# A change to a kernel

A Trainium2 kernel in raw Bass. Each change is traced through the code before it is run; then its result is given, and at the end why.

## The inputs

From the reference program:

~~~python
D_MODEL = 1024
BATCH = 1
SEQ = 1024
DEPTH = 1
D_MIX = D_MODEL
RWKV_HEAD = 64
RWKV_HEADS = 8
RWKV_WIDTH = RWKV_HEADS * RWKV_HEAD
DECAY_LORA = 64
ICLR_LORA = 64
GATE_LORA = 128
MLA_HEADS = 8
MLA_NOPE = 64
MLA_ROPE = 32
MLA_V = 64
MLA_WIDTH = MLA_HEADS * MLA_V
Q_LORA = 384
KV_LORA = 256
ROPE_BASE = 10000.0
ATTN_BLOCK = 128
D_FF = 4 * D_MODEL
ALPHA = (2 * DEPTH) ** 0.25
BETA = (8 * DEPTH) ** -0.25
LN_EPS = 1e-5
RMS_EPS = 1e-6
GN_EPS = 64e-5
RWKV_SPLITS = [RWKV_WIDTH, RWKV_WIDTH, RWKV_WIDTH, DECAY_LORA, ICLR_LORA, GATE_LORA]
MLA_SPLITS = [Q_LORA, KV_LORA, MLA_ROPE]
RWKV_COLS = sum(RWKV_SPLITS)
MLA_COLS = sum(MLA_SPLITS)
IN_COLS = RWKV_COLS + MLA_COLS
kernel_name = "hymba_rwkv7_mla_deepnorm_layer"
_drawn_inputs = setup_inputs
def setup_inputs(seed: int = 0) -> dict:
    key = jax.random.key(seed)
    ks = jax.random.split(key, 26)
    f32 = jnp.float32
    nrm = lambda k, shape, s: jax.random.normal(k, shape, f32) * s
    L = DEPTH
    x = jax.random.normal(ks[0], (BATCH, SEQ, D_MODEL), f32)
    offset = jax.random.randint(ks[1], (BATCH, 1), 0, 4096, dtype=jnp.int32)
    positions = (offset + jnp.arange(SEQ, dtype=jnp.int32)[None, :]).astype(jnp.int32)
    return {
        "x": x,
        "positions": positions,
        "w_in": nrm(ks[2], (L, D_MODEL, IN_COLS), D_MODEL ** -0.5),
        "shift_mu": jax.random.uniform(ks[3], (L, RWKV_COLS), f32),
        "decay_w0": jax.random.uniform(ks[4], (L, RWKV_WIDTH), f32, -5.0, 1.0),
        "decay_w2": nrm(ks[5], (L, DECAY_LORA, RWKV_WIDTH), 0.1),
        "iclr_a0": nrm(ks[6], (L, RWKV_WIDTH), 0.5),
        "iclr_a2": nrm(ks[7], (L, ICLR_LORA, RWKV_WIDTH), 0.1),
        "gate_g2": nrm(ks[8], (L, GATE_LORA, RWKV_WIDTH), GATE_LORA ** -0.5),
        "k_k": 0.85 + nrm(ks[9], (L, RWKV_WIDTH), 0.05),
        "k_a": 1.0 + nrm(ks[10], (L, RWKV_WIDTH), 0.05),
        "r_k": nrm(ks[11], (L, RWKV_HEADS, RWKV_HEAD), 0.1),
        "lnx_g": 1.0 + nrm(ks[12], (L, RWKV_WIDTH), 0.1),
        "lnx_b": nrm(ks[13], (L, RWKV_WIDTH), 0.01),
        "q_norm_g": 1.0 + nrm(ks[14], (L, Q_LORA), 0.1),
        "w_uq": nrm(ks[15], (L, Q_LORA, MLA_HEADS * (MLA_NOPE + MLA_ROPE)), Q_LORA ** -0.5),
        "kv_norm_g": 1.0 + nrm(ks[16], (L, KV_LORA), 0.1),
        "w_ukv": nrm(ks[17], (L, KV_LORA, MLA_HEADS * (MLA_NOPE + MLA_V)), KV_LORA ** -0.5),
        "w_out": nrm(ks[18], (L, D_MIX, D_MODEL), BETA * D_MIX ** -0.5),
        "ln1_g": 1.0 + nrm(ks[19], (L, D_MODEL), 0.1),
        "ln1_b": nrm(ks[20], (L, D_MODEL), 0.01),
        "w_ffn1": nrm(ks[21], (L, D_MODEL, D_FF), D_MODEL ** -0.5),
        "w_ffn2": nrm(ks[22], (L, D_FF, D_MODEL), BETA * D_FF ** -0.5),
        "ln2_g": 1.0 + nrm(ks[23], (L, D_MODEL), 0.1),
        "ln2_b": nrm(ks[24], (L, D_MODEL), 0.01),
    }
def setup_inputs(seed=0):
    import zlib
    import numpy as np
    out = dict(_drawn_inputs(seed))
    spreads = {}
    factors = {'decay_w2': 5.632,
     'k_k': 61.592,
     'k_a': 17.667,
     'lnx_g': 8.275,
     'lnx_b': 64.0,
     'q_norm_g': 8.0,
     'kv_norm_g': 7.917,
     'ln1_b': 5.671,
     'ln2_b': 5.711}
    for name, (base, spread) in spreads.items():
        noise = np.random.default_rng([zlib.crc32(name.encode()), seed]).standard_normal(out[name].shape)
        drawn = base * np.exp(spread * noise) if base else spread * noise
        out[name] = __import__('jax').numpy.asarray(drawn.astype(out[name].dtype))
    for name, factor in factors.items():
        out[name] = (out[name] * factor).astype(out[name].dtype)
    return out
~~~

## The kernel

This version passes the check below. Parts that the changes do not touch are left out, as marked.

~~~python
from contextlib import ExitStack
import numpy as np
import concourse.bass as bass
from concourse import mybir
ALU = mybir.AluOpType
ACT = mybir.ActivationFunctionType
F32 = mybir.dt.float32
F32R = mybir.dt.float32r
I32 = mybir.dt.int32
AX_X = mybir.AxisListType.X
P = 128
D = 1024
S = 1024
KT = D // P
TT = S // P
HALF = 512
NH = 8
HD = 64
# ... lines 19 to 25 left out
DFF = 4096
# ... lines 27 to 60 left out
    def wait(self, n=None):
# ... lines 62 to 71 left out
    def at(self, name, kb, shape, dtype=F32):
        return self.nc.alloc_sbuf_tensor_at(name, shape, dtype, offset=BASE + int(kb * KB))
def sems(nc, ctx, *names):
    return [ctx.enter_context(nc.semaphore(n)) for n in names]
def project3(nc, outs, w_hi, w_lo, r_hi, r_lo, tiles):
    for kt in range(tiles):
# ... lines 78 to 96 left out
        last = nc.tensor.matmul(out[:, c, tt, :], square[:, tt * P:(tt + 1) * P], ones_block[:, 0:P:HD],
                                start=True, stop=True)
# ... lines 99 to 104 left out
def input_projection(nc, mem, k, t, x, w_in, positions):
    x_tok = mem.at("x_tok", 38 + 48, [P, TT, D])
    x_hi = mem.at("xT_hi", 118, [P, KT, S], F32R)
    x_lo = mem.at("xT_lo", 150, [P, KT, S], F32R)
# ... lines 109 to 111 left out
    hT, cols, ident, ps = k.hT, k.cols, k.ident, k.ps
# ... lines 113 to 120 left out
    dram = lambda name, shape: nc.dram_tensor(name, shape, F32, kind="Internal").ap()
# ... lines 122 to 146 left out
    LATENTS = ((T_CQ, QLT, C_QG, QL), (T_CKV, KVLT, C_KVG, KVL))
    Z, A_, W, X = 4, 6, 6, 4
    SUM_BANK = (0, 0, 2, 2)
# ... lines 150 to 159 left out
    sums = lambda c: ps[:, SUM_BANK[c], 0:RT * TT * 2].rearrange("p (c t h) -> p c t h", c=RT, t=TT)
# ... lines 161 to 164 left out
    with ExitStack() as ctx:
# ... lines 166 to 179 left out
        normed, latents_hi, latents_lo, up_in, up_hi = sems(
# ... lines 181 to 191 left out
        def _(sp):
# ... lines 193 to 260 left out
        def _(pe):
# ... lines 262 to 353 left out
        def _(act):
# ... lines 355 to 467 left out
        def _(dve):
# ... lines 469 to 530 left out
            def normalise(n):
                step.wait()
                tile0, tiles, gain, _ = LATENTS[n]
# ... lines 534 to 587 left out
            for g in range(2):
                cut = slice(g * HALF, (g + 1) * HALF)
# ... lines 590 to 620 left out
        def _(pool):
# ... lines 622 to 639 left out
def mla(nc, mem, k, t):
    input_projection(nc, mem, k, t, *k.layer_in)
    hT, ident, ones, ps = k.hT, k.ident, k.ones, k.ps
# ... lines 643 to 680 left out
    dram = lambda name, shape: nc.dram_tensor(name, shape, F32, kind="Internal").ap()
# ... lines 682 to 686 left out
    A, O = (0, 1), (6, 7)
# ... lines 688 to 705 left out
    STAGE = {name: (n % 2, n) for n, name in enumerate(STAGED)}
    def pieces(name):
        kind, i = name
        j, _ = STAGE[name]
        rows = ROPE if kind == "rope" else HD
        first = HD if kind == "rope" else 0
        heads = range(P // rows * i, P // rows * (i + 1))
        out = []
        for src, sets_, far in ((stage_hi[j], k_hi if kind == "key" else q_hi, 0),
                                (stage_lo[j], k_lo if kind == "key" else q_lo, 1)):
            for a, h in enumerate(heads):
                if h < SETS:
                    out.append((sets_[h][first:first + rows, :], src[rows * a:rows * a + rows, :]))
            left = [a for a, h in enumerate(heads) if h >= SETS]
            if left:
                dst = {"nope": nope_d, "rope": rope_d, "key": key_d}[kind][far]
                at = rows * heads[left[0]]
                n = rows * len(left)
                out.append((dst[at:at + n, :], src[P - n:P, :]))
        return out
# ... lines 726 to 728 left out
    def nth(what, b):
        names = [name for name, _ in TAKES]
        return sum(b in banks for _, banks in TAKES[:names.index(what)])
    with ExitStack() as ctx:
# ... lines 733 to 739 left out
        made = sems(nc, ctx, "b_made0", "b_made1", "b_made2")
# ... lines 741 to 753 left out
        def _(sp):
# ... lines 755 to 849 left out
        def _(pe):
# ... lines 851 to 864 left out
            def up(banks, w, i, first, tiles):
                cut = slice(i * P, (i + 1) * P)
# ... lines 867 to 1003 left out
        def _(act):
# ... lines 1005 to 1085 left out
        def _(dve):
# ... lines 1087 to 1115 left out
            def invert(h, n):
                cut = slice(P * n, P * (n + 1))
# ... lines 1118 to 1157 left out
        def _(pool):
# ... lines 1159 to 1179 left out
            def solve_steps(js):
                for j in js:
                    shape = [P, RT, j, SB - 1 - j]
                    part = outer[:, :, 0:j * (SB - 1 - j)].rearrange("p c (a b) -> p c a b", a=j)
# ... lines 1184 to 1205 left out
        at = tt % 4 * P
        last = nc.tensor.matmul(outs[tt // 4][:, at:at + P], wide[:, tt * P:(tt + 1) * P], ident[:], start=True, stop=True)
    return last
SB = 16
# ... lines 1210 to 1213 left out
def rwkv_chunks(nc, mem, k):
    ident, ps = k.ident, k.ps
    hT, cum, kk_all, beta, mask, merge = k.hT, k.cum_all, k.kk_all, k.beta_all, k.mask, k.own_merge
    at = [118.0]
# ... lines 1218 to 1233 left out
    inv_t, inv, low_t = ([first] + new(name, tile, copies=2)
# ... lines 1235 to 1239 left out
    prod = new("product", tile)
# ... lines 1241 to 1245 left out
    FIRST, LEVELS = 4, 2
# ... lines 1247 to 1253 left out
    with ExitStack() as ctx:
# ... lines 1255 to 1266 left out
        def _(sp):
            for n in range(4):
                part = slice(n * S // 4, (n + 1) * S // 4)
# ... lines 1270 to 1284 left out
        def _(pe):
# ... lines 1286 to 1411 left out
        def _(act):
# ... lines 1413 to 1456 left out
        def _(dve):
# ... lines 1458 to 1492 left out
            def invert_sums(n):
                part = slice(P * n, P * (n + 1))
                step.mark(V.reciprocal(k.att_sum[:, part], k.att_sum[:, part]))
            def last_head_split(n):
# ... lines 1497 to 1504 left out
                else:
                    src, part = slice(64 * (n - 2), 64 * (n - 1)), slice((n - 2) * HALF, (n - 1) * HALF)
# ... lines 1507 to 1535 left out
        def _(pool):
# ... lines 1537 to 1553 left out
def mix_ffn(nc, mem, k, t, out):
    ps, x1, ident = k.ps, k.x1, k.ident
    HK = KT // 2
    NU = DFF // (2 * P)
    NP = NU // 2
    LO, HI = slice(0, HALF), slice(HALF, S)
    dram = lambda name, shape: nc.dram_tensor(name, shape, F32, kind="Internal").ap()
    HIDDEN = ("h11", "h21", "h22", "s1", "s2", "s3", "s4")
    hid_d = {n: dram(f"hid_{n}", [P, NU, HALF]) for n in HIDDEN}
# ... lines 1563 to 1574 left out
    x_hi, x_lo = k.x1T_hi, k.x1T_lo
# ... lines 1576 to 1586 left out
    t_hi = {n: mem.at(f"t{n}_hi", 126 + 16 * (n - 2), [P, HK, HALF], F32R) for n in (2, 3, 4)}
    t_lo = {n: mem.at(f"t{n}_lo", 134 + 16 * (n - 2), [P, HK, HALF], F32R) for n in (2, 3, 4)}
    MOVING = {
# ... lines 1590 to 1597 left out
    STILL = {"p1": "a11", "p2": "a12", "p3": "s4", "p4": "a22", "p5": "s1", "p6": "s2", "p7": "s3"}
# ... lines 1599 to 1603 left out
    def quarters(kb, i, first=0):
        return landed[kb][:, i, first * HK:, :].rearrange("p (c k) m -> p c (k m)", k=HK)
# ... lines 1606 to 1610 left out
    def pieces(tag, *spec):
        made, where = [], {}
        for i, (names, raw, hi, lo) in enumerate(spec):
            shape = [P, len(names), HALF]
            if raw is None:
                raw = mem.at(f"w{tag}_{i}_raw", lo, shape)[:]
            made.append((raw, mem.at(f"w{tag}_{i}_hi", hi, shape, F32R), mem.at(f"w{tag}_{i}_lo", lo, shape, F32R)))
            where.update({n: (i, j) for j, n in enumerate(names)})
# ... lines 1619 to 1626 stand in the diff
                     (S12_, None, 46, 54), (S34_, None, 50, 58))
    third_set = pieces("2", (A12_, third[:, 0:2, :, :].rearrange("p c k m -> p c (k m)"), 190, 194),
                       (("a22",), third_a22[:].rearrange("p (c k) m -> p c (k m)", c=1), 182, 184),
                       (S12_, None, 198, 202), (S34_, None, 174, 178))
    wset = lambda u: (first_set, second_set, third_set)[u] if u < 3 else (even_set, odd_set)[u % 2]
    def raw_of(u, name):
        made, where = wset(u)
        i, j = where[name]
        return made[i][0][:, j, :]
    p1_sb = mem.at("p1_sb", 186, [P, HALF])
    u3_sb = mem.at("u3_sb", 66, [P, HALF])
    u2_sb = mem.at("u2_sb", 68, [P, HALF])
# ... lines 1639 to 1655 stand in the diff
    for r, (a, b, c, d) in enumerate(STAGE):
        pair = lambda name, kb, dt=F32: mem.at(f"stage{r}_{name}", kb, [P, 2, HALF], dt)
        stage.append({"a_raw": pair("a_raw", a), "a_lo": pair("a_lo", a, F32R), "a_hi": pair("a_hi", b, F32R),
                      "b_raw": pair("b_raw", c), "b_lo": pair("b_lo", c, F32R), "b_hi": pair("b_hi", d, F32R)})
# ... lines 1660 to 1664 left out
    u3_all = [mem.at(f"u3_all{h}", kb, [P, 2, HALF]) for h, kb in enumerate((90, 186))]
# ... lines 1666 to 1680 left out
    PAIR_BANK = ((6, 0), (2, 4))
    banks = lambda b, n: ps[:, b:b + n, :]
    with ExitStack() as ctx:
        x_in, rows_in, init, w_whi, w_split, mix_mm, mixed, var_done, sd_done, scaled, normed, last_normed = sems(
# ... lines 1685 to 1687 left out
        xlo_ready, xraw_done, xlow_hi, xlow_lo, x1_out = sems(
            nc, ctx, "f_xlow_ready", "f_xlow_raw", "f_xlow_hi", "f_xlow_lo", "f_x1_out")
        b12_ready, b22_ready, b12_hi, b12_lo, b22_hi, b22_lo, t1_made, t2_made, t3_made, t4_made, first_mm, relu0 = sems(
            nc, ctx, "f_b12_ready", "f_b22_ready", "f_b12_hi", "f_b12_lo", "f_b22_hi", "f_b22_lo", "f_t1_made",
            "f_t2_made", "f_t3_made", "f_t4_made", "f_first_mm", "f_relu0")
        t_split = {n: sems(nc, ctx, f"f_t{n}_hi", f"f_t{n}_lo") for n in (1, 2, 3, 4)}
        w1_in, hi_w, lo_w, sums_w, prod, copied, sums_c, hid_done, sums_h = sems(
            nc, ctx, "f_w1_in", "f_hi_w", "f_lo_w", "f_sums_w", "f_prod", "f_copied", "f_sums_c",
            "f_hid_done", "f_sums_h")
        spilled = {n: sems(nc, ctx, f"f_spilled_{n}")[0] for n in HIDDEN}
        stage_in = sems(nc, ctx, *(f"g_stage_in{r}" for r in range(RING)))
        slot_in, x_back, rows2_in, combined, hi2, lo2, step_mm, out_mm, copied2, read2, based, added2 = sems(
# ... lines 1700 to 1703 left out
            nc, ctx, "e_init", "e_dot_in", "e_dot_mm", "e_bonus", "e_sq", "e_var_mm", "e_root", "e_scaled", "e_wide",
            "e_spread", "e_gate_mm", "e_done")
# ... lines 1706 to 1712 stand in the diff
            xt = t["x"].rearrange("o (t p) d -> p (o t) d", p=P)
            sp.wait_ge(dot_in, RT)
            sp.dma_start(x1[:, 0:4, :], xt[:, 0:4, :]).then_inc(x_in, 16)
            for i in range(AHEAD, KT):
# ... lines 1717 to 1724 left out
            def load1(u):
                if u == 2:
                    sp.dma_start(third[:, 0:2, :, :].rearrange("p c k m -> p (c k) m"), t["w_ffn1"][u]).then_inc(w1_in, 16)
                    sp.dma_start(third[:, 2, :, :], t["w_ffn1"][u + NU][:, 0:HK, :]).then_inc(w1_in, 16)
                    sp.dma_start(third_a22[:], t["w_ffn1"][u + NU][:, HK:KT, :]).then_inc(w1_in, 16)
                    return
                for i in range(2):
                    sp.dma_start(landing(u)[:, i, :, :], t["w_ffn1"][u + NU * i]).then_inc(w1_in, 16)
# ... lines 1733 to 1739 stand in the diff
                r = q % RING
                if q >= RING:
                    sp.wait_ge(step_mm, q - RING + 1)
                sp.wait_ge(spilled[A_OF[i]], 16 * (2 * p + 2))
                sp.dma_start(stage[r]["a_raw"][:], hid_d[A_OF[i]][:, 2 * p:2 * p + 2, :]).then_inc(stage_in[r], 16)
                rows, cols = B_OF[i]
                src = t["w_ffn2"][rows * NP + p][:, :, (LO, HI)[cols]]
                dst = slot[:, p, :, :] if i == 0 and p >= 2 else stage[r]["b_raw"][:]
                sp.dma_start(dst, src).then_inc(stage_in[r], 16)
            sp.wait_ge(w_split, KT)
            load1(0)
            for tt in range(4):
                sp.wait_ge(normed, tt + 1)
                sp.dma_start(x1_d[:, tt, :], x1[:, tt, :]).then_inc(x1_out, 16)
            sp.wait_ge(xlo_ready, KT)
            sp.wait_ge(x1_out, 64)
            sp.wait_ge(lo_w, 1)
            load1(1)
            for tt in range(4, TT):
                if tt < TT - 1:
                    sp.wait_ge(normed, tt + 1)
# ... lines 1761 to 1784 stand in the diff
                    load2(2)
                spill(u - 1, *SUMS)
                spill(u, ("h22", hid_done, 1), ("h11", hid_done, 3))
                if u == NU - 1:
                    sp.wait_ge(prod, prods(u, "p2"))
# ... lines 1790 to 1796 stand in the diff
                        sp.wait_ge(spilled[n], 16 * NU)
                load2(q)
                if q == 5:
                    for p in range(2):
                        sp.dma_start(slot[:, p, :, :], t["w_ffn2"][p][:, :, LO]).then_inc(slot_in, 16)
# ... lines 1802 to 1804 left out
                if q == 20:
                    sp.wait_ge(hid_done, 4 * NU)
# ... lines 1807 to 1812 left out
            for h in range(2):
                sp.wait_ge(ready2, TT + h)
                sp.dma_start(out[0, tt * P:(tt + 1) * P, (LO, HI)[h]], xo[:, tt, (LO, HI)[h]]).then_inc(stored, 16)
            sp.wait_ge(stored, 16 * (TT + 1))
        @block.tensor
        def _(pe):
            def products(tt, kts):
                tok, bank = slice(tt * P, (tt + 1) * P), mix_bank(tt)
# ... lines 1821 to 1867 left out
            def turn_low(kts):
                for kt in kts:
# ... lines 1870 to 1872 left out
            def turn_high(kt):
                if kt >= 2:
                    pe.wait_ge(b12_hi, kt - 1)
# ... lines 1876 to 1888 stand in the diff
                i, j = where[STILL[name]]
                _, a_hi, a_lo = made[i]
                b_hi, b_lo = MOVING[name]
                cut = slice(kt * P, (kt + 1) * P)
                for n, (a, b) in enumerate(((a_hi, b_hi), (a_hi, b_lo), (a_lo, b_hi))):
                    last = nc.tensor.matmul(ps[:, bank_of(u, name), :], a[:, j, cut], b(kt), start=kt == 0 and n == 0,
                                            stop=kt == HK - 1 and n == 2)
                return last
            def whole(u, name):
                i, _ = wset(u)[1][STILL[name]]
                pe.wait_ge(lo_w, split_base(u) + i + 1)
                for kt in range(HK):
                    last = one(u, name, kt)
                last.then_inc(prod, 1)
# ... lines 1903 to 1938 left out
            products(2, W_ORDER[4:]).then_inc(mix_mm, 1)
            gate(1, 2)
            spreading(1, 2)
            pe.wait_ge(mixed, 2)
# ... lines 1943 to 1945 left out
            products(3, W_ORDER[4:]).then_inc(mix_mm, 1)
            pe.wait_ge(gn_done, 2 * RT)
            pe.wait_ge(yr_lo_done, 2 * RT)
            for tt in range(4, TT - 1):
                if tt == TT - 2:
                    pe.wait_ge(mixed, 5)
                products(tt, W_ORDER).then_inc(mix_mm, 1)
            pe.wait_ge(mixed, 6)
            pe.wait_ge(normed, 4)
            turn_low(range(4))
            products(TT - 1, W_ORDER[:4])
            turn_low(range(4, KT))
# ... lines 1958 to 2004 stand in the diff
                i, p = divmod(q, NP)
                s = stage[q % RING]
                bank = PAIR_BANK[i % 2][tt // 2] + tt % 2
                tok = slice(tt * P, (tt + 1) * P)
                for n, (a, b) in enumerate((("a_hi", "b_hi"), ("a_hi", "b_lo"), ("a_lo", "b_hi"))):
                    last = nc.tensor.matmul(ps[:, bank, :], s[a][:, j, tok], s[b][:, j, :],
# ... lines 2011 to 2017 stand in the diff
                if p == 0:
                    pe.wait_ge(*BEFORE[i])
# ... lines 2020 to 2032 left out
        def _(act):
            A = nc.scalar.activation
            COPY = ACT.Copy
            def w_high(u, i):
                raw, hi, _ = wset(u)[0][i]
                A(hi[:], raw, COPY).then_inc(hi_w, 1)
# ... lines 2039 to 2096 left out
            act.wait_ge(w1_in, 32)
            w_high(0, 0)
            w_high(0, 1)
            for tt in range(2, TT - 1):
                root(tt)
            for kt in range(KT):
                act.wait_ge(xlo_ready, kt + 1)
                A(xt_raw[:, kt, :], ps[:, kt % 4, :], COPY).then_inc(xraw_done, 1)
                A(x_hi[:, kt, LO], ps[:, kt % 4, :], COPY).then_inc(xlow_hi, 1)
# ... lines 2106 to 2111 stand in the diff
                A(t_hi[4][:, kt, :], ps[:, b12_bank(kt), :], COPY).then_inc(b12_hi, 1)
                act.wait_ge(b22_ready, kt + 1)
                A(x_hi[:, HK + kt, HI], ps[:, b22_bank(kt), :], COPY).then_inc(b22_hi, 1)
            def high_t(n, kt):
                made = {1: t1_made, 2: t2_made, 3: t3_made, 4: t4_made}[n]
                src = {1: b12_raw[:, kt, :], 2: xt_raw[:, kt, :], 3: t3_raw[:, kt, :], 4: xt_raw[:, HK + kt, :]}[n]
                dst = x_hi[:, kt, HI] if n == 1 else t_hi[n][:, kt, :]
                act.wait_ge(made, kt + 1)
# ... lines 2120 to 2148 stand in the diff
                act.wait_ge(stage_in[q % RING], 32 * (q // RING + 1))
                A(s["a_hi"][:], s["a_raw"][:], COPY).then_inc(hi2, 1)
                if i in COMBINED:
# ... lines 2152 to 2174 stand in the diff
                        high2(q)
            def root2(tt):
                act.wait_ge(var2, LAST_TILES.index(tt) + 1)
                A(sd2[:, tt:tt + 1], mean_var2[:, tt, 1:2], ACT.Sqrt, bias=eps[:]).then_inc(root2_done, 1)
            def keep(i):
                dst = (p1_all, p5_all)[i]
                act.wait_ge(step_mm, NP * (i + 1))
                for h in range(2):
                    A(dst[:, 2 * h:2 * h + 2, :], banks(PAIR_BANK[i][h], 2), COPY).then_inc(copied2, 1)
# ... lines 2184 to 2194 left out
        def _(dve):
# ... lines 2196 to 2198 left out
            def w_low(u, i):
                raw, hi, lo = wset(u)[0][i]
                dve.wait_ge(hi_w, split_base(u) + i + 1)
                V.tensor_tensor(lo[:], raw, hi[:].bitcast(F32), ALU.subtract).then_inc(lo_w, 1)
# ... lines 2203 to 2262 left out
            def mix_in(tt):
                dve.wait_ge(x_in, 16 if tt < 4 else 32)
                dve.wait_ge(mix_mm, tt + 1)
                bank = mix_bank(tt)
# ... lines 2267 to 2284 left out
            for tt in range(2, TT):
                if tt == TT - 1:
                    for kt in range(KT):
                        dve.wait_ge(xraw_done, kt + 1)
                        dve.wait_ge(xlow_hi, kt + 1)
                        V.tensor_tensor(x_lo[:, kt, LO], xt_raw[:, kt, :], x_hi[:, kt, LO].bitcast(F32), ALU.subtract)\
                            .then_inc(xlow_lo, 1)
# ... lines 2292 to 2296 left out
                if tt == 3:
                    w_low(0, 0)
                    w_low(0, 1)
            last, tt = x1[:, TT - 1, :], slice(TT - 1, TT)
            dve.wait_ge(sd_done, TT)
            step.mark(V.reciprocal(sd1[:, tt], sd1[:, tt]))
            dve.wait_ge(rows_in, 32)
            step.mark(V.scalar_tensor_tensor(last, last, mean_var1[:, TT - 1, 0:1], gain1[:], ALU.subtract, ALU.mult))
# ... lines 2305 to 2310 stand in the diff
                    .then_inc(b12_lo, 1)
                dve.wait_ge(b22_hi, kt + 1)
                V.tensor_tensor(x_lo[:, HK + kt, HI], ps[:, b22_bank(kt), :], x_hi[:, HK + kt, HI].bitcast(F32), ALU.subtract)\
                    .then_inc(b22_lo, 1)
                V.tensor_tensor(t3_raw[:, kt, :], ps[:, b22_bank(kt), :], b12_raw[:, kt, :], ALU.subtract).then_inc(t3_made, 1)
            def low_t(n, kt):
                src = {1: b12_raw[:, kt, :], 2: xt_raw[:, kt, :], 3: t3_raw[:, kt, :], 4: xt_raw[:, HK + kt, :]}[n]
                hi, lo = (x_hi[:, kt, HI], x_lo[:, kt, HI]) if n == 1 else (t_hi[n][:, kt, :], t_lo[n][:, kt, :])
                dve.wait_ge(t_split[n][0], kt + 1)
                if n == 3:
                    dve.wait_ge(t2_made, kt + 1)
# ... lines 2322 to 2341 stand in the diff
                dve.wait_ge(hi2, 2 * q + h + 1)
                if h == 0:
                    V.tensor_tensor(s["a_lo"][:], s["a_raw"][:], s["a_hi"][:].bitcast(F32), ALU.subtract).then_inc(lo2, 1)
# ... lines 2345 to 2370 stand in the diff
                settle(u, 1)
                added(u, "p7", u3_sb[:], u2_sb[:])
                if nxt < NU:
                    w_low(nxt, 3)
                settle(u, 2)
                dve.wait_ge(sums_h, 4 * u)
                dve.wait_ge(spilled["h22"], 16 * u)
                added(u, "p5", hid["h22"][:], u3_sb[:])
                added(u, "p5", hid["h12"][:], u2_sb[:])
# ... lines 2380 to 2388 left out
                dve.wait_ge(spilled["h11"], 16 * u)
# ... lines 2390 to 2399 left out
            def read(i):
                dve.wait_ge(step_mm, NP * (i + 1))
                bank = PAIR_BANK[i % 2]
# ... lines 2403 to 2421 left out
            def base(n):
                dve.wait_ge(read2, 4)
                for h in range(2):
                    if n < 2:
                        at, part = xo[:, 4 + 2 * h:6 + 2 * h, (HI, LO)[n]], u3_all[h][:]
                    else:
                        at, part = xo[:, 2 * h:2 * h + 2, LO], p1_all[:, 2 * h:2 * h + 2, :]
# ... lines 2429 to 2444 left out
            for q in range(2, STEPS):
# ... lines 2446 to 2451 left out
                if q in STATS_AT:
                    tt = LAST_TILES[STATS_AT.index(q)]
                    dve.wait_ge(added2, 2)
                    dve.wait_ge(read2, 6)
# ... lines 2456 to 2463 left out
            for tt in range(4):
# ... lines 2465 to 2469 left out
                finish(tt, (slice(0, D),) if tt < 3 else (LO, HI))
        @block.gpsimd
        def _(pool):
            G = nc.gpsimd
            step = k.pool_steps.on(pool)
            def sums(u):
# ... lines 2476 to 2493 stand in the diff
                pool.wait_ge(scaled, tt + 1)
# ... lines 2495 to 2502 stand in the diff
                pool.wait_ge(t3_made, kt + 1)
                pool.wait_ge(b12_lo, kt + 1)
                G.tensor_tensor(b12_raw[:, kt, :], b12_raw[:, kt, :], b11, ALU.subtract).then_inc(t1_made, 1)
                pool.wait_ge(t1_made, kt + 1)
                G.tensor_tensor(b11, t3_raw[:, kt, :], b11, ALU.add).then_inc(t2_made, 1)
            for kt in range(HK):
# ... lines 2509 to 2527 stand in the diff
                s, at = stage[q % RING]["b_raw"][:], slot[:, p, :, :]
                pool.wait_ge(stage_in[q % RING], 32 * (q // RING + 1))
# ... lines 2530 to 2537 left out
            def add(i):
                first, kept, ready = {3: (4, (p5_all,), (based, 0)), 5: (0, (u2_all, p5_all), (read2, 6))}[i]
                for h in range(2):
                    pool.wait_ge(ready[0], ready[1] + h + 1)
                    at = xo[:, first + 2 * h:first + 2 * h + 2, HI]
                    for part in kept:
                        if part is p5_all and len(kept) > 1:
                            pool.wait_ge(added2, 3 + 2 * h)
                        G.tensor_tensor(at, at, part[:, 2 * h:2 * h + 2, :], ALU.add).then_inc(added2, 1)
# ... lines 2547 to 2554 left out
    mem = Memory(nc)
# ... lines 2556 to 2591 left out
        k.ps = ctx.enter_context(nc.psum_tensor("banks", [P, 8, HALF], F32))
# ... lines 2593 to 2605 left out
    last = np.concatenate([np.zeros((D, HD), np.float32), pe, pe[:, swap]], axis=1)
# ... lines 2607 to 2650 left out
~~~

## The check

Each version is built for the chip and then run in the instruction-level simulator with its race detector on. The run must end, and the outputs must be finite and agree with the reference within bounds. A version can fail by a data race, a semaphore race, a deadlock, NaN or inf, wrong values, a read of memory that it has not written, or a refusal by the build. The simulator fills memory that was never written with NaN and refuses most reads of bytes that still belong to an earlier tile.

## Change 1, to the kernel above

~~~diff
--- before.py
+++ after.py
@@ -1619,8 +1619,7 @@
         return made, where
     A12_, S12_, S34_ = ("a11", "a12"), ("s1", "s2"), ("s3", "s4")
     first_set = pieces("0", (A12_, quarters(190, 0), 198, 190), (("a21", "a22"), quarters(190, 1), 202, 194))
-    second_set = pieces("1", (A12_, quarters(46, 0), 42, 38), (("s2", "s4"), quarters(46, 0), 54, 46),
-                        (("s3", "a22"), quarters(46, 1), 58, 50), (("s1",), None, 62, 188))
+    second_set = pieces("1", (A12_, quarters(46, 0), 42, 46), (("a21", "a22"), quarters(46, 1), 38, 50))
     even_set = pieces("e", (A12_, quarters(70, 0), 190, 194), (("a22",), quarters(70, 1, 1), 182, 184),
                       (S12_, None, 198, 202), (S34_, None, 174, 178))
     odd_set = pieces("o", (A12_, quarters(70, 0), 42, 38), (("a22",), quarters(70, 1, 1), 62, 64),
@@ -1639,17 +1638,22 @@
     hid = {n: mem.at(f"tile_{n}", 78 + 2 * i, [P, HALF])
            for i, n in enumerate(("h11", "h12", "h21", "h22", "s1", "s2", "s3", "s4"))}
     ORDER = ("p1", "p5", "p6", "p7", "p3", "p2", "p4")
-    order = lambda u: ("p1", "p2", "p3", "p7", "p5", "p6", "p4") if u == 1 else ORDER
+    PLAIN = 2
     BANKS = (4, 5, 6, 7, 0, 1, 2, 3)
     READ = {"p1": 1, "p6": 1, "p7": 2, "p5": 4, "p3": 5, "p2": 6, "p4": 7}
-    FIRST = ("h11", "h21", "h12", "h22")
-    nth = lambda u, name: 7 * (u - 1) + order(u).index(name)
+    nth = lambda u, name: 7 * (u - PLAIN) + ORDER.index(name)
     bank_of = lambda u, name: BANKS[nth(u, name) % 8]
     b12_bank = lambda kt: 4 + 2 * (kt % 2)
     b22_bank = lambda kt: 5 + 2 * (kt % 2)
-    first_relu = [mem.at(f"first_relu{i}", kb, [P, HALF]) for i, kb in enumerate((174, 176, 70, 72))]
+    RELU = {(u, f"h{i + 1}{h + 1}"): 4 * h + 2 * u + i for u in range(PLAIN) for h in range(2) for i in range(2)}
+    first_relu = [mem.at(f"first_relu{i}", kb, [P, HALF]) for i, kb in enumerate((54, 56, 58, 60, 62, 188, 54, 56))]
+    S_NAMES = ("s1", "s2", "s3", "s4")
+    def hidden(u, name):
+        if u < PLAIN and name[0] == "h":
+            return first_relu[RELU[u, name]]
+        return hid[("h11", "h12", "h21", "h22")[S_NAMES.index(name)]] if u == 0 else hid[name]
     landed_by = lambda u: 32 * (u + 1) + (16 if u >= 2 else 0)
-    split_base = lambda u: 0 if u == 0 else 4 * u - 2
+    split_base = lambda u: 2 * u if u < 2 else 4 * u - 4
     RING = 6
     STAGE = ((190, 194, 198, 202), (174, 178, 182, 70), (6, 10, 14, 18), (22, 26, 30, 34), (38, 42, 46, 50), (74, 78, 82, 86))
     stage = []
@@ -1706,7 +1710,7 @@
         yr_hi_done, yr_lo_done = sems(nc, ctx, "e_yr_hi", "e_yr_lo")
         block = ctx.enter_context(nc.Block())
         half = (LO, HI)
-        prods = lambda u, name: 7 * (u - 1) + order(u).index(name) + 1
+        prods = lambda u, name: nth(u, name) + 1
         T_ALL = HK
         @block.sync
         def _(sp):
@@ -1733,7 +1737,7 @@
             def spill(u, *which):
                 for name, done, count in which:
                     sp.wait_ge(done, 4 * u + count)
-                    sp.dma_start(hid_d[name][:, u, :], hid[name][:]).then_inc(spilled[name], 16)
+                    sp.dma_start(hid_d[name][:, u, :], hidden(u, name)[:]).then_inc(spilled[name], 16)
             SUMS = (("s1", sums_h, 1), ("s3", sums_h, 2), ("s2", sums_h, 3), ("s4", sums_h, 4))
             def load2(q):
                 i, p = divmod(q, NP)
@@ -1761,24 +1765,28 @@
                 else:
                     sp.wait_ge(last_normed, 1)
                 sp.dma_start(x1_d[:, tt, :], x1[:, tt, :]).then_inc(x1_out, 16)
-            sp.wait_ge(sums_w, 4)
             sp.wait_ge(b12_ready, HK)
             sp.wait_ge(b22_ready, HK)
             sp.wait_ge(x1_out, 16 * TT)
             load1(2)
-            spill(0, ("h22", hid_done, 1), ("h11", hid_done, 3), ("h21", hid_done, 4))
-            for u in range(1, NU):
+            for done in t_split[1]:
+                sp.wait_ge(done, T_ALL)
+            sp.wait_ge(sums_w, 1)
+            sp.wait_ge(hi_w, split_base(2) + 1)
+            load1(3)
+            HIDS = (("h22", hid_done, 1), ("h11", hid_done, 3), ("h21", hid_done, 4))
+            spill(0, *HIDS)
+            spill(0, *SUMS)
+            spill(1, *HIDS)
+            for u in range(PLAIN, NU):
                 if u < NU - 2:
-                    if u == 1:
-                        sp.wait_ge(hid_done, 4)
-                        sp.wait_ge(t_split[1][1], T_ALL)
                     sp.wait_ge(lo_w, split_base(u + 1) + 2)
-                    sp.wait_ge(sums_w, 4 * (u + 1))
+                    sp.wait_ge(sums_w, 4 * u)
                     load1(u + 2)
                 if u == NU - 1:
-                    sp.wait_ge(prod, 7 * (NU - 2))
+                    sp.wait_ge(prod, 7 * (NU - 1 - PLAIN))
                     sp.wait_ge(lo_w, split_base(NU))
-                    sp.wait_ge(sums_w, 4 * (NU - 1))
+                    sp.wait_ge(sums_w, 4 * (NU - PLAIN))
                     load2(0)
                     load2(1)
                     sp.wait_ge(prod, prods(u, "p5"))
@@ -1790,7 +1798,7 @@
                     load2(3)
                 spill(u, ("h21", hid_done, 4))
             spill(NU - 1, *SUMS)
-            sp.wait_ge(prod, 7 * (NU - 1))
+            sp.wait_ge(prod, 7 * (NU - PLAIN))
             for q in range(4, STEPS):
                 if q == 5:
                     for n in HIDDEN:
@@ -1876,13 +1884,18 @@
                     pe.wait_ge(t3_made, kt - 1)
                 turn(b12_bank(kt), 4, kt).then_inc(b12_ready, 1)
                 turn(b22_bank(kt), 4, HK + kt).then_inc(b22_ready, 1)
-            def first(i, kt, b_hi, b_lo, bank):
-                made, _ = first_set
-                _, a_hi, a_lo = made[i]
-                j, cut = kt // HK, slice(kt % HK * P, (kt % HK + 1) * P)
-                for n, (a, b) in enumerate(((a_hi, b_hi), (a_hi, b_lo), (a_lo, b_hi))):
-                    last = nc.tensor.matmul(ps[:, bank, :], a[:, j, cut], b, start=kt == 0 and n == 0,
-                                            stop=kt == KT - 1 and n == 2)
+            def plain(u, i, cut, kts):
+                if cut == LO:
+                    right = lambda kt: (x_hi[:, kt, LO], x_lo[:, kt, LO])
+                else:
+                    right = lambda kt: (t_hi[4][:, kt, :], t_lo[4][:, kt, :]) if kt < HK else (x_hi[:, kt, HI], x_lo[:, kt, HI])
+                _, a_hi, a_lo = (first_set, second_set)[u][0][i]
+                for kt in kts:
+                    b_hi, b_lo = right(kt)
+                    j, at = kt // HK, slice(kt % HK * P, (kt % HK + 1) * P)
+                    for n, (a, b) in enumerate(((a_hi, b_hi), (a_hi, b_lo), (a_lo, b_hi))):
+                        last = nc.tensor.matmul(ps[:, 2 * u + i, :], a[:, j, at], b, start=kt == 0 and n == 0,
+                                                stop=kt == KT - 1 and n == 2)
                 return last
             def one(u, name, kt):
                 made, where = wset(u)
@@ -1958,47 +1971,39 @@
             products(TT - 1, W_ORDER[4:]).then_inc(mix_mm, 1)
             pe.wait_ge(lo_w, 2)
             pe.wait_ge(xlow_hi, HK + 2)
-            for part in range(2):
-                pe.wait_ge(xlow_lo, HK * (part + 1))
+            pe.wait_ge(xlow_lo, HK)
+            for i in range(2):
+                plain(0, i, LO, range(HK))
+            pe.wait_ge(mixed, TT)
+            pe.wait_ge(normed, TT - 1)
+            pe.wait_ge(last_normed, 1)
+            turn_high(0)
+            turn_high(1)
+            pe.wait_ge(xlow_lo, KT)
+            for i in range(2):
+                plain(0, i, LO, range(HK, KT)).then_inc(first_mm, 1)
+            for i in range(2):
+                turn_high(2 + i)
+                pe.wait_ge(lo_w, 3 + i)
+                plain(1, i, LO, range(KT)).then_inc(first_mm, 1)
+            pe.wait_ge(b12_lo, HK)
+            pe.wait_ge(b22_lo, HK)
+            for u in range(PLAIN):
                 for i in range(2):
-                    for kt in range(HK * part, HK * (part + 1)):
-                        last = first(i, kt, x_hi[:, kt, LO], x_lo[:, kt, LO], i)
-                    if part:
-                        last.then_inc(first_mm, 1)
-                if not part:
-                    pe.wait_ge(mixed, TT)
-                    pe.wait_ge(normed, TT - 1)
-                    pe.wait_ge(last_normed, 1)
-                    for kt in range(2):
-                        turn_high(kt)
-            for kt in range(HK):
-                pe.wait_ge(b12_lo, kt + 1)
-                pe.wait_ge(b22_lo, kt + 1)
-                for i in range(2):
-                    for n, part in enumerate((kt, HK + kt)):
-                        b_hi, b_lo = (t_hi[4][:, kt, :], t_lo[4][:, kt, :]) if n == 0 else (x_hi[:, part, HI], x_lo[:, part, HI])
-                        made, _ = first_set
-                        _, a_hi, a_lo = made[i]
-                        cut = slice(kt * P, (kt + 1) * P)
-                        for m, (a, b) in enumerate(((a_hi, b_hi), (a_hi, b_lo), (a_lo, b_hi))):
-                            last = nc.tensor.matmul(ps[:, 2 + i, :], a[:, n, cut], b, start=kt == 0 and n == 0 and m == 0,
-                                                    stop=kt == HK - 1 and n == 1 and m == 2)
-                    if kt == HK - 1:
-                        last.then_inc(first_mm, 1)
-                if kt + 2 < HK:
-                    turn_high(kt + 2)
+                    pe.wait_ge(relu0, 2 * u + i + 1)
+                    plain(u, i, HI, range(KT)).then_inc(first_mm, 1)
             BUILT = {"p7": t_split[3][1], "p5": t_split[1][1], "p6": t_split[2][1], "p4": t_split[4][1]}
-            for u in range(1, NU):
-                for name in order(u):
+            for u in range(PLAIN, NU):
+                for name in ORDER:
                     n = nth(u, name)
                     if n == 0:
                         pe.wait_ge(t3_made, HK)
                     elif 4 <= n < 8:
-                        pe.wait_ge(relu0, n - 3)
+                        pe.wait_ge(relu0, n + 1)
                     elif n >= 8:
                         before, j = divmod(n - 8, 7)
-                        pe.wait_ge(sums_c, 7 * before + READ[order(before + 1)[j]])
-                    if u == 1 and name in BUILT:
+                        pe.wait_ge(sums_c, 7 * before + READ[ORDER[j]])
+                    if u == PLAIN and name in BUILT:
                         pe.wait_ge(BUILT[name], T_ALL)
                     whole(u, name)
             def pair(q, j, tt):
@@ -2011,7 +2016,7 @@
                                             start=p == 0 and j == 0 and n == 0,
                                             stop=p == NP - 1 and j == 1 and n == 2)
                 return last
-            BEFORE = ((sums_c, 7 * (NU - 2) + 4), (sums_c, 7 * (NU - 1)), (copied2, 2), (copied2, 4), (read2, 2), (read2, 4),
+            BEFORE = ((sums_c, 7 * (NU - 1 - PLAIN) + 4), (sums_c, 7 * (NU - PLAIN)), (copied2, 2), (copied2, 4), (read2, 2), (read2, 4),
                       (read2, 6))
             for q in range(LAST):
                 i, p = divmod(q, NP)
@@ -2106,6 +2111,7 @@
             root(TT - 1)
             act.wait_ge(w1_in, 64)
             w_high(1, 0)
+            w_high(1, 1)
             def second_half(kt):
                 act.wait_ge(b12_ready, kt + 1)
                 A(b12_raw[:, kt, :], ps[:, b12_bank(kt), :], COPY)
@@ -2120,29 +2126,34 @@
                 A(dst, src, COPY).then_inc(t_split[n][0], 1)
             def first_part(i):
                 act.wait_ge(first_mm, i + 1)
-                if i >= 2:
-                    act.wait_ge(t_split[1][1], T_ALL)
-                A(first_relu[i][:], ps[:, i, :], ACT.Relu).then_inc(relu0, 1)
-            second_half(0)
-            second_half(1)
+                if i >= 6:
+                    act.wait_ge(sums_h, 4)
+                    act.wait_ge(spilled[("h11", "h21")[i - 6]], 16)
+                A(first_relu[i][:], ps[:, i % 4, :], ACT.Relu).then_inc(relu0, 1)
+            for kt in range(HK):
+                second_half(kt)
+            act.wait_ge(x1_out, 16 * TT)
             first_part(0)
             first_part(1)
-            second_half(2)
-            second_half(3)
             for kt in range(HK):
                 high_t(3, kt)
-            act.wait_ge(x1_out, 16 * TT)
-            act.wait_ge(sums_w, 4)
-            for i in (1, 2, 3):
-                w_high(1, i)
+            first_part(2)
+            first_part(3)
             for kt in range(HK):
                 high_t(1, kt)
                 high_t(2, kt)
-            act.wait_ge(first_mm, 4)
+            first_part(4)
+            first_part(5)
+            act.wait_ge(w1_in, landed_by(2))
+            w_high(2, 0)
+            w_high(2, 1)
+            act.wait_ge(sums_w, 4)
+            w_high(2, 2)
+            w_high(2, 3)
+            first_part(6)
+            first_part(7)
             for kt in range(HK):
                 high_t(4, kt)
-            first_part(2)
-            first_part(3)
             def high2(q):
                 i, p = divmod(q, NP)
                 s = stage[q % RING]
@@ -2152,23 +2163,21 @@
                     act.wait_ge(combined, COMBINED.index(i) * NP + p + 1)
                 src = slot[:, p, :, :] if i in (1, 2) or (i == 0 and p >= 2) else s["b_raw"][:]
                 A(s["b_hi"][:], src, COPY).then_inc(hi2, 1)
-            for u in range(1, NU):
+            for u in range(PLAIN, NU):
                 nxt = u + 1
                 if nxt < NU:
                     act.wait_ge(w1_in, landed_by(nxt))
-                    if nxt > 2:
-                        act.wait_ge(prod, 7 * (nxt - 2))
+                    if nxt > 3:
+                        act.wait_ge(prod, 7 * (nxt - 3))
                     w_high(nxt, 0)
-                if u > 1:
-                    act.wait_ge(sums_c, 7 * (u - 2) + 6)
+                if u > PLAIN:
+                    act.wait_ge(sums_c, 7 * (u - 3) + 6)
                 act.wait_ge(prod, prods(u, "p1"))
                 A(p1_sb[:], ps[:, bank_of(u, "p1"), :], COPY).then_inc(copied, 1)
                 if nxt < NU:
                     w_high(nxt, 1)
-                    act.wait_ge(sums_w, 4 * nxt)
+                    act.wait_ge(sums_w, 4 * (nxt - 1))
                     w_high(nxt, 2)
-                    if nxt == 2:
-                        act.wait_ge(hid_done, 4)
                     w_high(nxt, 3)
                 else:
                     for q in range(4):
@@ -2305,6 +2314,7 @@
             step.wait()
             V.scalar_tensor_tensor(last, last, sd1[:, tt], bias1[:], ALU.mult, ALU.add).then_inc(last_normed, 1)
             w_low(1, 0)
+            w_low(1, 1)
             def second_half(kt):
                 dve.wait_ge(b12_hi, kt + 1)
                 V.tensor_tensor(t_lo[4][:, kt, :], b12_raw[:, kt, :], t_hi[4][:, kt, :].bitcast(F32), ALU.subtract)\
@@ -2322,20 +2332,29 @@
                 V.tensor_tensor(lo, src, hi.bitcast(F32), ALU.subtract).then_inc(t_split[n][1], 1)
             for kt in range(HK):
                 second_half(kt)
-            for i in (1, 2, 3):
-                w_low(1, i)
-            dve.wait_ge(first_mm, 4)
-            for n in (3, 1, 2, 4):
+            for n in (3, 1, 2):
                 for kt in range(HK):
                     low_t(n, kt)
+            def first_squares(u):
+                for name in ("h22", "h12", "h11", "h21"):
+                    i = RELU[u, name]
+                    dve.wait_ge(relu0, i + 1)
+                    V.tensor_tensor(first_relu[i][:], first_relu[i][:], first_relu[i][:], ALU.mult).then_inc(hid_done, 1)
+            first_squares(0)
             w_low(2, 0)
+            dve.wait_ge(sums_w, 1)
+            for i in (1, 2, 3):
+                w_low(2, i)
+            first_squares(1)
+            for kt in range(HK):
+                low_t(4, kt)
             def squared(name):
                 V.scalar_tensor_tensor(hid[name][:], hid[name][:], 0.0, hid[name][:], ALU.max, ALU.mult).then_inc(hid_done, 1)
             def added(u, name, dst, part):
                 dve.wait_ge(prod, prods(u, name))
                 V.tensor_tensor(dst, ps[:, bank_of(u, name), :], part, ALU.add).then_inc(sums_c, 1)
             def settle(u, n):
-                dve.wait_ge(sums_c, 7 * (u - 1) + n)
+                dve.wait_ge(sums_c, 7 * (u - PLAIN) + n)
             def low2(q, h):
                 i, p = divmod(q, NP)
                 s = stage[q % RING]
@@ -2345,26 +2364,17 @@
                     return
                 src = slot[:, p, :, :] if i in (1, 2) or (i == 0 and p >= 2) else s["b_raw"][:]
                 V.tensor_tensor(s["b_lo"][:], src, s["b_hi"][:].bitcast(F32), ALU.subtract).then_inc(lo2, 1)
-            dve.wait_ge(t_split[4][1], T_ALL)
-            dve.wait_ge(t_split[4][0], T_ALL)
-            for name in ("h22", "h12", "h11", "h21"):
-                i = FIRST.index(name)
-                dve.wait_ge(relu0, i + 1)
-                V.tensor_tensor(hid[name][:], first_relu[i][:], first_relu[i][:], ALU.mult).then_inc(hid_done, 1)
-            dve.wait_ge(x1_out, 16 * TT)
-            for u in range(1, NU):
+            for u in range(PLAIN, NU):
                 nxt = u + 1
                 if nxt < NU:
-                    if u > 1:
-                        w_low(nxt, 0)
-                    else:
-                        dve.wait_ge(sums_w, 5)
+                    w_low(nxt, 0)
                     w_low(nxt, 1)
-                if u == 1:
-                    dve.wait_ge(sums_w, 8)
-                    dve.wait_ge(hid_done, 4)
+                if u == PLAIN:
+                    dve.wait_ge(sums_w, 4)
+                    for name in S_NAMES:
+                        dve.wait_ge(spilled[name], 16)
                 settle(u, 0)
-                dve.wait_ge(copied, u)
+                dve.wait_ge(copied, u - 1)
                 added(u, "p6", u2_sb[:], p1_sb[:])
                 if nxt < NU:
                     w_low(nxt, 2)
@@ -2476,18 +2486,20 @@
                 a11, a12, a21, a22 = (block_of(u, n) for n in ("a11", "a12", "a21", "a22"))
                 s1, s2, s3, s4 = (raw_of(u, n) for n in ("s1", "s2", "s3", "s4"))
                 if u == 2:
-                    pool.wait_ge(first_mm, 4)
-                elif u > 2:
-                    pool.wait_ge(prod, 7 * (u - 2))
+                    pool.wait_ge(first_mm, 6)
+                elif u == 3:
+                    pool.wait_ge(first_mm, 8)
+                    for name in ("h11", "h21", "h22"):
+                        pool.wait_ge(spilled[name], 32)
+                else:
+                    pool.wait_ge(prod, 7 * (u - 3))
                 pool.wait_ge(w1_in, landed_by(u))
                 G.tensor_tensor(s1, a21, a22, ALU.add).then_inc(sums_w, 1)
-                pool.wait_ge(sums_w, 4 * (u - 1) + 1)
+                pool.wait_ge(sums_w, 4 * (u - 2) + 1)
                 G.tensor_tensor(s3, a11, a21, ALU.subtract).then_inc(sums_w, 1)
-                if u == 1:
-                    pool.wait_ge(lo_w, 3)
-                pool.wait_ge(sums_w, 4 * (u - 1) + 2)
+                pool.wait_ge(sums_w, 4 * (u - 2) + 2)
                 G.tensor_tensor(s2, s1, a11, ALU.subtract).then_inc(sums_w, 1)
-                pool.wait_ge(sums_w, 4 * (u - 1) + 3)
+                pool.wait_ge(sums_w, 4 * (u - 2) + 3)
                 G.tensor_tensor(s4, a12, s2, ALU.subtract).then_inc(sums_w, 1)
             pool.wait_ge(rows_in, 32)
             for tt in range(TT - 1):
@@ -2495,8 +2507,6 @@
                 step.mark(G.tensor_tensor(x1[:, tt, :], x1[:, tt, :], gain1[:], ALU.mult))
                 step.wait()
                 G.tensor_tensor(x1[:, tt, :], x1[:, tt, :], bias1[:], ALU.add).then_inc(normed, 1)
-            pool.wait_ge(mix_mm, TT)
-            sums(1)
             pool.wait_ge(xlow_lo, KT)
             for kt in range(HK):
                 b11 = xt_raw[:, kt, :]
@@ -2509,19 +2519,28 @@
                 pool.wait_ge(t2_made, kt + 1)
                 G.tensor_tensor(xt_raw[:, HK + kt, :], xt_raw[:, HK + kt, :], xt_raw[:, kt, :], ALU.subtract).then_inc(t4_made, 1)
             def hidden_sums(u):
-                h11, h12, h21, h22, s1, s2, s3, s4 = (hid[n][:] for n in ("h11", "h12", "h21", "h22", "s1", "s2", "s3", "s4"))
+                h11, h12, h21, h22, s1, s2, s3, s4 = (hidden(u, n)[:] for n in ("h11", "h12", "h21", "h22") + S_NAMES)
+                if u == 0:
+                    pool.wait_ge(t4_made, HK)
+                if u < PLAIN:
+                    for done in t_split[(2, 4)[u]]:
+                        pool.wait_ge(done, T_ALL)
                 for name, ready, a, b, dst, op in (("s1", 2, h12, h22, s1, ALU.add), ("s3", 3, h11, h12, s3, ALU.subtract),
                                                    ("s2", 3, s1, h11, s2, ALU.subtract), ("s4", 4, h21, s2, s4, ALU.subtract)):
                     pool.wait_ge(hid_done, 4 * u + ready)
-                    if u:
+                    if u >= PLAIN:
                         pool.wait_ge(spilled[name], 16 * u)
                     if name in ("s2", "s4"):
                         pool.wait_ge(sums_h, 4 * u + (2 if name == "s2" else 3))
                     G.tensor_tensor(dst, a, b, op).then_inc(sums_h, 1)
-            for u in range(1, NU):
+            sums(2)
+            hidden_sums(0)
+            hidden_sums(1)
+            for u in range(PLAIN, NU):
                 if u < NU - 1:
                     sums(u + 1)
-                hidden_sums(u - 1)
+                if u > PLAIN:
+                    hidden_sums(u - 1)
             hidden_sums(NU - 1)
             def combine(q):
                 i, p = divmod(q, NP)
~~~

### Trace

1. The diff in order, what each hunk alters:
   - `second_set` shrinks to two pieces: hi at 42 and 38, raw/lo at 46 and 50.
   - `PLAIN = 2`; `nth`, `prods`, `split_base` are rebased. Eight `first_relu` tiles sit at 54, 56, 58, 60, 62, 188, 54, 56, and `hidden(u, name)` selects buffers.
   - sync queue: `load1(3)` moves ahead of the loop, u=0 and u=1 spill ahead of it, and the counts change.
   - tensor: `plain` replaces `first` on banks 0..3, with new `relu0` and `sums_c` waits.
   - scalar: `w_high(1,1)`, eight `first_part`, an early `w_high(2,*)`, then the loop from 2.
   - vector: `w_low(1,1)`, `first_squares`, an early `w_low(2,*)`, and waits on `spilled` for the four s names.
   - gpsimd: `sums(1)` is removed, `sums(2)` and `sums(3)` get new waits, and `hidden_sums(0)`, `hidden_sums(1)` come before the loop.

2. Counts. `hi_w` and `lo_w` give 2 for u=0, 2 for u=1, then 4 each. `split_base` is 0, 2, 4, 8, and `split_base(16)` = 60 = 4 + 14·4. `w1_in` lands 32, 64, 112, 144, and `landed_by` agrees. `sums_w` is 4 after `sums(2)` and 8 after `sums(3)`; the last is 56 = 4·(16−2). `prod` reaches 91 after u=14, as `7 * (NU - 1 - PLAIN)` says. The counts agree.

3. Banks of the plain products. LO of (u,i) goes to bank 2u+i and raises `first_mm` 1..4. HI goes to the same banks after `relu0` 1..4 and raises 5..8. Could bank 2 or 3 still hold a low turn? `xlow_lo` KT follows `xlow_hi` KT, so it does not. Products n=0..3 use banks 4..7, after `b12_lo`, `b22_lo` and `t3_made` at HK. n=4..7 use banks 0..3 and wait for `relu0` 5..8, the second read of each bank. This closes.

4. Operands of HI. `t_hi[4]` holds b12 until `high_t(4, kt)` overwrites it. That stands after `first_part(7)`, which waits for `first_mm` 8. `low_t(4)` follows `t_split[4][0]`. `high_t(1)` writes `x_hi[:, 0:4, HI]`, which `plain` does not read. This closes.

5. Relu tiles, 2 KiB each. 54..64 is free of `second_set` (38..54). Index 6 reuses index 0 and index 7 reuses index 1. `first_part(6)` waits for `sums_h` 4 and `spilled["h11"]` 16, and `first_part(7)` for `spilled["h21"]` 16, so readers are done. `sums(3)` writes 54..62 after `first_mm` 8 and h11, h21, h22 spilled to 32; h12 has only readers that `hidden_sums(1)` finished earlier on the same queue. `w_high(3,1)` writes 62 after `sums_h` 4. This closes. The addresses of `x1`, `third` and `b12_raw` are left out, so the wait on `x1_out` cannot be fully checked.

6. Early `w_low(2, 1)`: it may overwrite a22 in place, and `sums_w` 1 says s1 has read it. `w_high(2,0)` writes 190, where the lo of `first_set` lies, after `first_mm` 6, the last `plain(0,...)`. This closes.

7. Could the start deadlock? `first_part(6)` needs `hidden_sums(0)`, which needs `sums(2)` (`first_mm` 6), `t4_made`, `t_split[2]` and `hid_done` 4. Those need `relu0` 6 only. Spills of h11 and h21 need `load1(3)`, hence `hi_w` 5, which precedes `first_part(6)`. `hidden_sums(1)` needs `t_split[4]`, after `first_squares(1)`, which needs `relu0` 8. No cycle.

8. Shared DMA semaphores: can one wait see two DMAs? For `w1_in`, `load1(3)` waits for `sums_w` 1 and `hi_w` 5, so both waiters of 112 have passed. For `spilled["h11"]` at 16, the u=1 spill needs `hid_done` 7, hence `relu0` 8, which lies past the scalar wait. Both close.

9. The same question for the s names. The new vector wait at u=2 is `dve.wait_ge(spilled[name], 16)` for s1..s4. DMA one is `spill(0, *SUMS)`. DMA two is `spill(u - 1, *SUMS)` at u=2, which is `spill(1, *SUMS)`, on the same `spilled[name]`.
   - Before DMA two the sync queue waits for `lo_w` 10, `sums_w` 8 and `sums_h` 5.
   - `lo_w` 10 comes from `w_low(3, 1)`, which the vector queue issues just before its wait.
   - `sums_w` 8 comes from `sums(3)`, behind `spilled` 32 for h11, h21, h22 only.
   - `sums_h` 5 comes from `hidden_sums(1)`. Earlier each `hidden_sums(u)` with u ≥ 1 waited for `spilled[name]` at 16·u. The guard is now `if u >= PLAIN`, so at u=1 it is skipped, because u=0 and u=1 use different tiles (78..86 and 86..94).

   So nothing says DMA one has finished when DMA two is issued, and nothing says the vector wait has passed.

10. Does the queue order help? Both DMAs are issued from sync. The Trainium skill's DMA page says that completion is not FIFO per issuing engine, and that with two DMAs in flight on one semaphore a threshold can be met by a mix of their increments before the first has landed. So 16 on `spilled["s1"]` may consist of some of each. The vector engine then writes `hid["h11"]`..`hid["h22"]` at 78..86, which are the sources of DMA one.

11. Does a later wait repair it? `dve.wait_ge(sums_h, 4 * u)` = 8 orders the gpsimd readers, not the DMA. `dve.wait_ge(spilled["h22"], 16 * u)` concerns the h22 DMA, not s4, although `hid["h22"]` holds s4 of u=0. The 32 in `hidden_sums(2)` on each s name is a full total, but it guards another write. The finding stands.

12. Weighing. Counts, banks, tile reuse and progress close. The open place is the wait for 16 on `spilled["s1"]`..`["s4"]`, which increments of `spill(0, ...)` and `spill(1, ...)` can both meet. The order is missing on every schedule, even if the values usually come out right. A data race on 78..86 would follow from the same gap, but the ambiguous wait comes first. The forecast is a semaphore race; a checker that treats same-queue DMAs as ordered would let it pass.

Verdict before the run: it fails with a semaphore race (chance of passing: 30 in 100).

### Result

The version passed the check. It also gave the right result on a Trainium2 chip.

## Why change 1 passed

A near version failed with a data race:

~~~text
RaceCondition: Single-core race (core 0)
WRITE(w2_1_lo_8133) without proper synchronization with prior op READ(w_third_a22_8101) which is Pool instruction #122, but this WRITE is only synchronized with Pool instructions through #117.
Prior Instruction I-14253 :  PL TensorTensor wait:S[f_w1_in]>=112 out=[dt.float32@w2_2_raw_8134_set:[[1024, 128], [1, 512]]] in=[dt.float32@w_third_8100_set+1024:[[1536, 128], [1, 512]], dt.float32@w_third_a22_8101_set:[[512, 128], [1, 512]]] op=AluOpType.add  update:S[f_sums_w]++1
[cut]
~~~

From that version to this one:

~~~diff
--- before.py
+++ after.py
@@ -2342,5 +2342,7 @@
                     V.tensor_tensor(first_relu[i][:], first_relu[i][:], first_relu[i][:], ALU.mult).then_inc(hid_done, 1)
             first_squares(0)
-            for i in range(4):
+            w_low(2, 0)
+            dve.wait_ge(sums_w, 1)
+            for i in (1, 2, 3):
                 w_low(2, i)
             first_squares(1)
~~~

The most exposed new line is vector's in-place `w_low(2, 1)`. Its target, `w2_1_lo`, shares bytes with `third_a22`, which gpsimd still has to read in `G.tensor_tensor(s1, a21, a22, ALU.add)`.

`dve.wait_ge(sums_w, 1)` holds it back. With `sums(1)` gone, the first increment of `sums_w` belongs to exactly that add in `sums(2)`. The near version ran `for i in range(4): w_low(2, i)` without the wait, and its message names the pair: the write to `w2_1_lo` against Pool #122 (I-14253), with vector synchronized only through #117. The old kernel had `dve.wait_ge(sums_w, 5)` there.

The s spills that the trace blamed also hold. Sync issues `spill(0, *SUMS)`, then `spill(1, *HIDS)`. At u=2 it waits for `sums_w` 8 before `spill(1, *SUMS)`, and `sums(3)` cannot start before `spilled` is 32 for h11, h21 and h22. Each spill has 128 partitions outermost, so k = 16. The skill's DMA page says that an engine's increment lands only after every earlier write of that engine. So the first s spills and their increments have landed before the second are issued, and 16 can come only from the first. That the checker clears it by this same path is likely; no message says so.

The trace in hindsight. Step 9 went wrong. It set down that `sums(3)` is "behind `spilled` 32 for h11, h21, h22 only" and concluded that "nothing says DMA one has finished when DMA two is issued". It assumed that the full count of a later DMA says nothing about an earlier one.

The DMA page's example is a later k = 1 DMA behind a k = 16 one. Here `hid_d[name][:, u, :]` and the tiles are both [128, 512], so each uses all 16 engines, and the increments are strongly ordered behind that engine's earlier writes. The printed `sp.wait_ge(sums_w, 4 * u)` then gates the second s spill.

Step 10 used the warning about two DMAs in flight without showing that both could be in flight. Step 11's "the finding stands" and step 12's "missing on every schedule" fall with it. Step 6 did reach the protected `w_low(2, 1)`, though in one clause and with "may overwrite".

To carry over. When spills of two units share a semaphore, follow the issuing queue's waits before the second spill and count the engines of any DMA in between: full counts of a later 16-engine DMA on the same queue cover the earlier one. When an in-place split is moved earlier, check the wait for the other engine's read of the raw bytes.
